# A change to a kernel

A Trainium2 kernel in raw Bass. Each change is traced through the code before it is run; then its result is given, and at the end why.

## The inputs

From the reference program:

~~~python
D_MODEL = 1024
BATCH = 1
SEQ = 256
DEPTH = 2
GRID_W = 64
N_MEM = 256
HEAD_DIM = 64
N_MIX_HEADS = D_MODEL // HEAD_DIM
ML_HEADS = (3 * N_MIX_HEADS) // 8
NA_HEADS = (N_MIX_HEADS - ML_HEADS) // 2
GLA_HEADS = N_MIX_HEADS - ML_HEADS - NA_HEADS
ML_DIM = ML_HEADS * HEAD_DIM
NA_DIM = NA_HEADS * HEAD_DIM
GLA_DK = HEAD_DIM // 2
GLA_KDIM = GLA_HEADS * GLA_DK
GLA_VDIM = GLA_HEADS * HEAD_DIM
D_MIX = ML_DIM + NA_DIM + GLA_VDIM
GLA_RANK = 16
GLA_TAU = 16.0
NA_KH_MAX = 8
NA_KW = 16
ML_CHUNK = 128
GLA_CHUNK = 64
X_HEADS = 4
X_HEAD_DIM = D_MODEL // X_HEADS
D_FF = ((8 * D_MODEL // 3 + 127) // 128) * 128
EPS = 1e-6
IN_SIZES = (ML_DIM, ML_DIM, ML_DIM, ML_DIM, 4 * ML_HEADS,
            NA_DIM, NA_DIM, NA_DIM,
            GLA_KDIM, GLA_KDIM, GLA_VDIM, GLA_VDIM, 2 * GLA_RANK)
IN_COLS = sum(IN_SIZES)
kernel_name = 'hybrid_mlstm_natten_gla_encoder'
~~~

The reference program's inputs, by name, type and shape:

~~~text
x: float32 [1, 256, 1024]
mem: float32 [1, 256, 1024]
mix_norm_g: float32 [2, 1024]
w_in: float32 [2, 1024, 3512]
ml_conv_w: float32 [2, 3, 768]
ml_conv_b: float32 [2, 768]
ml_gate_b: float32 [2, 4, 6]
ml_norm_g: float32 [2, 384]
na_rpb: float32 [2, 5, 15, 31]
gla_a_w2: float32 [2, 2, 16, 160]
gla_a_b: float32 [2, 2, 160]
gla_norm_g: float32 [2, 320]
w_out: float32 [2, 1024, 1024]
xattn_norm_g: float32 [2, 1024]
mem_norm_g: float32 [2, 1024]
w_xq: float32 [2, 1024, 1024]
w_xk: float32 [2, 1024, 1024]
w_xv: float32 [2, 1024, 1024]
w_xo: float32 [2, 1024, 1024]
ffn_norm_g: float32 [2, 1024]
w_up: float32 [2, 1024, 5632]
ffn_conv_w: float32 [2, 3, 2816]
ffn_conv_b: float32 [2, 2816]
w_down: float32 [2, 2816, 1024]
final_norm_g: float32 [1024]
~~~

## The kernel

This version passes the check below. Parts that the changes do not touch are left out, as marked.

~~~python
from contextlib import ExitStack
import concourse.bass as bass
from concourse import mybir
F32 = mybir.dt.float32
F32R = mybir.dt.float32r
ALU = mybir.AluOpType
ACT = mybir.ActivationFunctionType
AX = mybir.AxisListType
P = 128
DM, T, DEPTH = 1024, 256, 2
GW, DH = 64, 64
MLH, NAH, GLH = 6, 5, 5
ML, NA, GK, GV = MLH * DH, NAH * DH, GLH * 32, GLH * DH
TT, KT = T // P, DM // P
# ... lines 15 to 21 left out
FF = 2816
NP = FF // 256
# ... lines 24 to 40 left out
        for half in halves:
# ... lines 42 to 91 left out
def layer_events(l):
    j = []
    def job(name, bank, unit=None, at=l):
        j.append(((at, name), bank, unit and (at, unit)))
# ... lines 96 to 170 left out
        job(f"n3_{i}", 2 + i)
    if l + 1 < DEPTH:
        job("xk0", 0, "xk0", at=l + 1)
    for p in range(NP + 1):
        if p < NP:
            job(f"fa{p}", (6, 0)[p % 2], f"fa{p}")
            if p == 0 and l + 1 == DEPTH:
                job("row", 0)
            job(f"fg{p}", (7, 1)[p % 2], f"fg{p}")
# ... lines 180 to 185 stand in the diff
for _l in range(1, DEPTH):
    NA_FILL[_l] = ((), (4,), (5,), (6,), (), (7,), ())
NA_OUT = (3, 5, 6)
NA_PAIRS = ((0, 1), (2, 3), (4,))
NA_K = range(3, 6)
XATTN = (("xq", 0), ("xq", 1), ("xq", 2), ("xs", 0), ("xs", 1), ("xq_begun", 3), ("xs", 2), ("xq", 3), ("xt", 0), ("xt", 1),
         ("xt", 2), ("xs", 3), ("xo_", 0), ("xo_", 1), ("xo_begun", 2), ("xt", 3), ("xo_", 2), ("xo_", 3))
def layer_drains(l):
    s, v = [], []
    s += ["xk1"] if l else []
# ... lines 196 to 216 left out
    v += [f"ga{i}" for i in (1, 2, 3, 0)] + [f"kv{i}" for i in range(2)]
    s += ["xv0_0"] + [f"go{i}" for i in range(4)] + ["xv0_1"]
    v += ["wo00", "wo01", "wo10", "wo11"]
    s += ["xv1_0", "xv1_1"]
    s += ["xs0", "xs1", "xs2", "xs3"]
    v += ["xq0", "xq1", "xq2", "xq3", "xt0", "xt1", "xt2", "xt3"]
    v += ["xw00", "xw01", "xw10", "xw11"]
    s = [(l, n) for n in s]
    s += [(l + 1, "xk0")] if l + 1 < DEPTH else []
# ... lines 226 to 232 stand in the diff
DONE = {n: i + 1 for i, (n, _, _) in enumerate(EVENTS) if n}
USED = {u: i + 1 for i, (_, _, u) in enumerate(EVENTS) if u}
assert len(USED) == U and len(DONE) == len(JOBS)
DRAIN = {}
for _e, _names in zip("AD", ([x for l in range(DEPTH) for x in layer_drains(l)[i]] for i in range(2))):
    for _i, _n in enumerate(_names):
        DRAIN[_n] = (_e, _i + 1)
BANK = dict(JOBS)
GROUPS = [(l, g) for l in range(DEPTH) for g in ("n1", "mem", "mx", "n2") + (("nmem",) if l + 1 < DEPTH else ()) + ("xo", "n3")]
# ... lines 242 to 250 left out
R_CW, R_CB, R_GB = 40, 58, 64
RA = 68
RB_W, RB_B, RB = 0, 66, 88
# ... lines 254 to 257 left out
def build(nc, a, out):
    with ExitStack() as ctx:
# ... lines 260 to 267 left out
        h = sb("h", [P, TT, DM])
        tmb = sb("tmb", [P, TT, DM])
# ... lines 270 to 287 left out
        fhi = sb("fhi", [P, 2, 2, T], F32R)
        flo = sb("flo", [P, 2, 2, T], F32R)
# ... lines 290 to 304 left out
        with ExitStack() as early:
            xvh = early.enter_context(nc.sbuf_tensor("xvh", [P, TT, DM], F32R))
            xvl = early.enter_context(nc.sbuf_tensor("xvl", [P, TT, DM], F32R))
        xk = sb("xk", [P, KT, T])
        xv = sb("xv", [P, TT, DM])
# ... lines 310 to 332 left out
        ss = sb("ss", [P, TT, 2])
        rt = sb("rt", [P, TT])
# ... lines 335 to 385 left out
        PAIR = {"n1": (xhi, xlo), "mem": (xhi, xlo), "mx": (yhi, ylo), "n2": (yhi, ylo), "nmem": (chi, clo), "prev_nmem": (chi, clo), "xo": (xhi, xlo),
# ... lines 387 to 399 left out
        te_done = sem("te_done")
        mix_lo_ready = sem("mix_lo_ready")
        squared = sem("squared")
        drained = {"A": sem("drained_act"), "D": sem("drained_dve")}
# ... lines 404 to 410 left out
        rstd_ready = sem("rstd_ready")
# ... lines 412 to 464 left out
        fin_ready = [sem(f"fin_ready{t}") for t in range(TT)]
        last_ready = sem("last_ready")
        stored = sem("stored")
        def is_filled(eng, l, name):
            eng.wait_ge(te_done, DONE[l, name])
        def is_used(eng, l, unit):
            eng.wait_ge(te_done, USED[l, unit])
        def is_drained(eng, l, name):
            e, i = DRAIN[l, name]
            eng.wait_ge(drained[e], i)
# ... lines 475 to 497 left out
        def _(sp):
# ... lines 499 to 521 left out
            for gu in range(U):
# ... lines 523 to 541 left out
                if name == "nva" and l == 0:
                    sp.wait_ge(memroot_ready, TT)
                    roots = a["mem_roots"]
                    for t in range(TT):
                        sp.dma_start(bass.AP(roots.tensor, roots.offset + t * P, [[1, P], [1, 1]]), rt[:, t:t + 1]).then_inc(memroot_out, 16)
# ... lines 547 to 621 left out
        def _(pe):
# ... lines 623 to 629 left out
            for l in range(DEPTH):
                def bank(name, *shape):
                    return bank_of(l, name, *shape)
                def free(name, at=l):
                    prev = before(at, name)
                    if prev:
                        is_drained(pe, *prev)
# ... lines 637 to 640 left out
                def split_mm(o, s_hi, s_lo, m_hi, m_lo, first, last):
                    mm(o, s_hi, m_hi, start=first, stop=False, skip_group_check=True)
                    mm(o, s_hi, m_lo, start=False, stop=False, skip_group_check=True)
                    return mm(o, s_lo, m_hi, start=False, stop=last, skip_group_check=True)
# ... lines 645 to 647 left out
                def fm_blocks(name, group, blocks, fresh=False, at=l, stepped=False, halves=0):
# ... lines 649 to 655 left out
                    hi, lo = weights(u, KT)
# ... lines 657 to 724 left out
                def tm_half(unit, half, names, n, group, fresh=False, tokens=(0, 1), ks=range(4), first=0, ends=3):
                    have((l, unit + half))
                    hi, lo = weights((l, unit + half), 4)
                    for t in tokens:
                        if half == "a" and ks[0] == first:
                            free(names[t])
                        for k in ks:
# ... lines 732 to 736 left out
                            way = from_the_end if unit in ("xv1", "xw1") and t == TT - 1 and kk == KT - 1 else (lambda v: v)
                            last = split_mm(way(bank(names[t])[:, 0:n]), x[0][:, s], x[1][:, s],
                                            way(hi[:, k, :]), way(lo[:, k, :]), kk == first, kk == KT - 1)
                        if (half == "b" or t == TT - 1) and k == ends:
                            last.then_inc(te_done, 1)
                def tm_alternating(unit, names, n, group, fresh):
# ... lines 743 to 753 left out
                    last.then_inc(te_done, 1)
# ... lines 755 to 762 left out
                def turn_tokens(group, t, src=tmb):
                    if src is h:
                        is_drained(pe, l, f"xw1{t}")
# ... lines 766 to 768 left out
                    for i in range(4):
                        for k in (i, i + 4):
                            last = nc.tensor.transpose(turned_bank(l, group, k)[:, t * P:(t + 1) * P], src[:, t, k * P:(k + 1) * P], ident[:])
                        if t == TT - 1:
                            last.then_inc(te_done, 1)
# ... lines 774 to 789 left out
                is_drained(pe, l, "mix")
                mm(bank("gp")[0:64, 0:T], perm[:, 0, :], gsb[:, :], start=True, stop=True, skip_group_check=True)
                mm(bank("gp")[64:P, 0:T], perm[:, 1, :], gsb[:, :], start=True, stop=True, skip_group_check=True).then_inc(te_done, 1)
# ... lines 793 to 798 left out
                for z in range(2):
                    for d in range(2):
                        r = slice(GATE_ROWS[z][d], GATE_ROWS[z][d] + 2 * RANK)
                        last = mm(bank(f"z{z}{d}")[:, 0:T], w2[r, :], gaT[r, :], start=True, stop=True, skip_group_check=True)
                        last.then_inc(te_done, 1)
# ... lines 804 to 812 left out
                last.then_inc(te_done, 1)
# ... lines 814 to 817 left out
                last.then_inc(te_done, 1)
                def ml_output(g):
                    is_drained(pe, l, f"mls{g}")
# ... lines 821 to 827 left out
                    last.then_inc(te_done, 1)
                for hh in range(MLH + 1):
                    if hh:
                        ml_output(hh - 1)
                    if hh < MLH and hh % 2 == 0:
# ... lines 833 to 835 left out
                        for jt in range(TT):
                            for x in range(2):
# ... lines 838 to 840 left out
                                if jt:
                                    last.then_inc(te_done, 1)
                    if hh < MLH:
                        fill(ML_FILL[hh])
                is_drained(pe, l, "nk")
                for hh in range(NAH + 2):
                    if hh in NA_OUT:
                        p = NA_OUT.index(hh)
                        is_drained(pe, l, f"nat{NA_PAIRS[p][-1]}")
# ... lines 850 to 857 left out
                        last.then_inc(te_done, 1)
                    if 1 <= hh <= NAH:
# ... lines 860 to 864 left out
                        last.then_inc(te_done, 1)
                    if hh < NAH and hh % 2 == 0:
# ... lines 867 to 869 left out
                        for b in range(4):
                            for n in both:
# ... lines 872 to 874 left out
                                if b == 3:
                                    last.then_inc(te_done, 1)
# ... lines 877 to 894 left out
                last.then_inc(te_done, 1)
# ... lines 896 to 899 left out
                last.then_inc(te_done, 1)
                for i in range(4):
                    free(f"ga{i}")
                for d in range(2):
                    for c in range(NCH):
                        for hh in (0, 1, 2, 3, 4):
# ... lines 906 to 910 left out
                            if (d, c) == (1, NCH - 1) and hh:
                                last.then_inc(te_done, 1)
                is_drained(pe, l, "kt1")
# ... lines 914 to 919 left out
                for j in range(3):
                    for hh in range(GLH):
                        for i in range(2):
# ... lines 923 to 928 left out
                            if j == 2 and hh == GLH - 1:
                                last.then_inc(te_done, 1)
# ... lines 931 to 948 left out
                for hh in (0, 4, 1, 2, 3):
# ... lines 950 to 952 left out
                    if hh:
                        last.then_inc(te_done, 1)
# ... lines 955 to 958 left out
                for i in range(4):
# ... lines 960 to 965 left out
                    last.then_inc(te_done, 1)
# ... lines 967 to 977 left out
                for kind, hh in XATTN:
                    if kind == "xq":
                        fm_alternating(f"xq{hh}", "n2", hh == 0, range(4 if ("xq_begun", hh) in XATTN else 0, KT))
                        continue
                    elif kind == "xq_begun":
                        fm_alternating(f"xq{hh}", "n2", False, range(4))
                        continue
                    elif kind == "xs":
                        pe.wait_ge(xk_lo_ready, 2 * l + hh // 2 + 1)
                        pe.wait_ge(xq_hi_ready, XH * l + hh + 1)
                        free(f"xs{hh}")
                        for i, (q, key) in enumerate(((xq_hi, xhi), (xq_hi, xlo), (xq_lo, xhi))):
                            if q is xq_lo:
                                is_drained(pe, l, f"xq{hh}")
# ... lines 992 to 995 left out
                    elif kind == "xt":
                        pe.wait_ge(xpn_ready, XH * l + hh + 1)
                        free(f"xt{hh}")
# ... lines 999 to 1001 left out
                    else:
# ... lines 1003 to 1005 left out
                        if not begun:
                            free(f"xo_{hh}")
                        for i, (value, share) in enumerate(((xvh, xpth), (xvl, xpth), (xvh, xptl))):
                            if kind == "xo_begun" and i or begun and not i:
                                continue
                            if share is xptl:
                                is_drained(pe, l, f"xt{hh}")
                            for f in range(2):
                                v = slice(hh * XD + f * P, hh * XD + (f + 1) * P)
# ... lines 1015 to 1017 left out
                    if kind != "xo_begun":
                        last.then_inc(te_done, 1)
# ... lines 1020 to 1025 left out
                for i in range(4):
                    free(f"n3_{i}")
                turn_tokens("n3", 0, tmb if l + 1 < DEPTH else h)
                if l + 1 < DEPTH:
                    fm_blocks("xk0", "nmem", [(1, 0, 4)], at=l + 1)
                turn_tokens("n3", 1, tmb if l + 1 < DEPTH else h)
                if l + 1 < DEPTH:
                    fm_blocks("xk0", "nmem", [(1, 4, KT)], at=l + 1)
                for p in range(NP + 1):
                    if p < NP:
                        if p == 0 and l + 1 == DEPTH:
                            fm_turned("fa0", "n3")
                            pe.wait_ge(inverse_ready, TT)
                            free("row")
                            for t in range(TT):
                                last = mm(bank("row")[:, t * P:(t + 1) * P], rt[:, t:t + 1].broadcast_to([P, P]), ident[:], start=True, stop=True,
                                          skip_group_check=True)
                            last.then_inc(te_done, 1)
                            fm_unit("fg0", "n3")
                        else:
                            fm_unit(f"fa{p}", "n3", p == 0)
                            fm_unit(f"fg{p}", "n3", stepped=p == 0)
                    if p:
                        g = p - 1
                        u = l, f"fd{g}"
                        have(u)
                        pe.wait_ge(flo_ready, NP * l + g + 1)
                        hi, lo = weights(u, 2)
# ... lines 1054 to 1060 stand in the diff
                                last = split_mm(way(bank(f"fd_{i}")), fhi[:, g % 2, k, s], flo[:, g % 2, k, s],
                                                way(hi[:, k, n * 512:(n + 1) * 512]), way(lo[:, k, n * 512:(n + 1) * 512]),
                                                g == 0 and k == 0, g == NP - 1 and k == 1)
                            if g == NP - 1 or i == 3:
                                last.then_inc(te_done, 1)
        @block.scalar
        def _(act):
            A = nc.scalar.activation
            nlink = [0]
            def link(ins):
                nlink[0] += 1
                ins.then_inc(act_chain, 1)
                act.wait_ge(act_chain, nlink[0])
            def drain(ins):
                ins.then_inc(drained["A"], 1)
            def table(f):
                A(spare[:, :], eps[:, :], f)
            def square(t, n, junk=tmb):
                c = slice(512 * n, 512 * n + 512)
                link(A(junk[:, t, c], h[:, t, c], ACT.Square, accum_out=ss[:, t, n:n + 1]))
                if n == 0:
                    link(A(ss[:, t, 0:1], ss[:, t, 0:1], ACT.Identity, scale=1.0 / DM, bias=eps[:, :]))
                else:
                    A(rt[:, t:t + 1], ss[:, t, 1:2], ACT.Sqrt, scale=1.0 / DM, bias=ss[:, t, 0:1]).then_inc(rstd_ready, 1)
            def square_all(src, t, junk=tmb):
                link(A(junk[:, t, :], src[:, t, :], ACT.Square, accum_out=ss[:, t, 0:1]))
                A(rt[:, t:t + 1], ss[:, t, 0:1], ACT.Sqrt, scale=1.0 / DM, bias=eps[:, :]).then_inc(rstd_ready, 1)
# ... lines 1088 to 1097 left out
            table(ACT.Sqrt)
# ... lines 1099 to 1101 left out
            A(rt[:, 1:2], ss[:, 1, 0:1], ACT.Sqrt, scale=1.0 / DM, bias=eps[:, :]).then_inc(rstd_ready, 1)
            for l in range(DEPTH):
                pcol = pcols[:, l, :]
                def bank(name, *shape):
                    return bank_of(l, name, *shape)
                def split_hi(unit):
                    hi_upto(l, unit)
                def turned(group, gcol):
                    for k in range(KT):
                        is_filled(act, l, f"{group}_{k % 4}")
                        if k >= 4:
                            lo_is(act, l, group, k - 4)
                        A(PAIR[group][0][:, k, :], turned_bank(l, group, k), ACT.Copy, scale=pcol[:, gcol + k:gcol + k + 1]
                          ).then_inc(xhi_ready, 1)
                def memory_hi(group, at, ks):
                    for k in ks:
                        A(PAIR[group][0][:, k, :], memT[:, k, :], ACT.Copy, scale=pcols[:, at, R_MN + k:R_MN + k + 1]).then_inc(xhi_ready, 1)
                def take_xk(at, j):
                    is_filled(act, at, f"xk{j}")
                    drain(A(xk[:, 2 * j:2 * j + 2, :], bank_of(at, f"xk{j}", 2, T), ACT.Copy))
                def take(nm):
                    is_filled(act, l, nm)
                    b = bank(nm)
                    b2T = bank(nm, 2, T)
                    if nm == "gk":
                        drain(A(gk[:, 0, :], b2T[:, 0, :], ACT.Copy))
                    elif nm == "nq":
                        A(by_column(naq[:, 0, :]), by_row(b2T[:, 0, :]), ACT.Copy, scale=DH ** -0.5)
                        drain(A(by_column(naq[:, 1, :]), by_row(b2T[:, 1, :]), ACT.Copy, scale=DH ** -0.5))
                    elif nm == "nk":
                        drain(A(nak[:, 0:2, :], b2T, ACT.Copy))
                    elif nm[0] == "o":
                        drain(A(eo[:, int(nm[-1]), :], b[:, 0:ML], ACT.Tanh, scale=0.5))
                    elif nm[:2] == "gg":
                        t = int(nm[-1])
                        A(gg[:, t, :], b[:, 0:GV], ACT.Copy)
                        drain(A(eg[:, t, :], b[:, 0:GV], ACT.Tanh, scale=0.5))
                    else:
                        drain(A((nav if nm[:2] == "nv" else gv)[:, int(nm[-1]), :], b[:, 0:GV], ACT.Copy))
# ... lines 1141 to 1144 left out
                else:
                    for t, n in ((0, 0), (0, 1), (1, 0)):
                        is_drained(act, l - 1, f"fd_{2 * n + t}")
                        square(t, n)
                    split_hi("mix")
                    is_drained(act, l - 1, "fd_3")
# ... lines 1151 to 1161 left out
                drain(A(gq[:, 0, :], bank("gq", 2, T)[:, 0, :], ACT.Copy, scale=32 ** -0.5))
                split_hi("nqk4")
                def conv(i):
                    is_filled(act, l, f"qk{i}")
                    for f in range(2):
                        j = 2 * i + f
                        last = A(qk[:, j, :], bank(f"qk{i}", 2, T)[:, f, :], ACT.Identity,
                                 scale=pcol[:, R_CW + 6 + j:R_CW + 7 + j], bias=pcol[:, R_CB + j:R_CB + j + 1])
# ... lines 1170 to 1177 left out
                drain(A(gk[0:32, 1, :], b[64:96, 0:T], ACT.Copy))
# ... lines 1179 to 1185 left out
                drain(A(nak[0:64, 2, :], b[64:128, 0:T], ACT.Copy))
# ... lines 1187 to 1189 left out
                for z in range(2):
                    for d in range(2):
                        is_filled(act, l, f"z{z}{d}")
                        drain(A(zs[:, 2 * d + z, :], bank(f"z{z}{d}")[:, 0:T], ACT.Identity,
                                bias=pcol[:, R_GB + 2 * d + z:R_GB + 2 * d + z + 1]))
# ... lines 1195 to 1202 left out
                A(gE[:, :], gE[:, :], ACT.Ln, bias=ones[0:64, 0:1]).then_inc(gln_ready, 1)
                A(zb, zb, ACT.Ln, bias=ones[:, 0:1]).then_inc(zl_ready, 1)
                conv(2)
                def silu_tanh(i):
                    is_drained(act, l, f"qk{i}")
                    A(qe[:, 2 * i:2 * i + 2, :], qk[:, 2 * i:2 * i + 2, :], ACT.Tanh, scale=0.5).then_inc(tanh_ready, 1)
# ... lines 1209 to 1211 left out
                for t in range(TT):
                    is_filled(act, l, f"v{t}")
                    drain(A(mv[:, t, :, 0:DH], bank(f"v{t}")[:, 0:ML].rearrange("p (h d) -> p h d", d=DH), ACT.Copy))
                split_hi("nk")
                is_drained(act, l, "gt")
# ... lines 1217 to 1220 left out
                for hh in range(MLH + 1):
                    if hh < MLH:
                        if hh:
                            act.wait_ge(decayed_ready, (MLH - 1) * l + hh)
                        else:
                            is_drained(act, l, "mlb0")
                        A(E[:, hh % 2, :], E[:, hh % 2, :], ACT.Exp).then_inc(e_ready, 1)
                    if hh:
                        g = hh - 1
                        is_filled(act, l, f"mlo{g}")
                        drain(A(hraw[:, :, :, g, :], bank(f"mlo{g}")[:, 0:260].rearrange("p (t d e) -> p t d e", t=TT, d=2), ACT.Copy))
                    if hh < MLH:
                        for i, nm in enumerate(ML_FILL[hh]):
# ... lines 1234 to 1237 left out
                            if hh == MLH - 1 and i == 0:
                                act.wait_ge(bc_ready, l + 1)
                                is_drained(act, l, f"mls{hh}")
                                A(b1[:], zc, ACT.Exp, scale=1.0 / 16).then_inc(eb_ready, 1)
                                A(b3[:], zc, ACT.Exp, scale=-1.0 / 16).then_inc(eb_ready, 1)
                            take(nm)
                split_hi("xk2" if l else "xk0")
                for hh in range(NAH + 2):
# ... lines 1246 to 1250 left out
                    if 1 <= hh <= NAH:
                        is_filled(act, l, f"nat{hh - 1}")
                        drain(A(npt[:, (hh - 1) % 2], bank(f"nat{hh - 1}", 4, P)[:, 0:2, :], ACT.Copy))
                    if hh < NAH and hh % 2 == 0:
                        for n in range(hh, min(hh + 2, NAH)):
                            is_drained(act, l, f"nas{n}")
                            for u in range(2):
                                last = A(np_[:, n % 2, u, :], np_[:, n % 2, u, :], ACT.Exp, scale=-1.0,
                                         bias=nmax[:, 2 * n + u:2 * n + u + 1], accum_out=nsum[:, 2 * n + u:2 * n + u + 1])
# ... lines 1260 to 1274 left out
                def head_root(v, i):
                    act.wait_ge(hsum_ready, 2 * l + i)
                    A(v, v, ACT.Sqrt, scale=1.0 / DH, bias=eps[:, :]).then_inc(hroot_ready, 1)
# ... lines 1278 to 1281 left out
                drain(A(xv[:, 0, 0:512], bank("xv0_0"), ACT.Copy))
                for i in range(4):
                    is_filled(act, l, f"go{i}")
                    if i:
                        drain(A(glh[:, :, i, :], bank(f"go{i}")[:, 0:P].rearrange("p (t d) -> p t d", t=TT), ACT.Copy))
                    else:
                        drain(A(glh[:, :, 0:GLH:4, :], bank("go0")[:, 0:2 * P].rearrange("p (g t d) -> p t g d", g=2, t=TT), ACT.Copy))
                split_hi("wo0a")
                is_filled(act, l, "xv0_1")
                drain(A(xv[:, 1, 0:512], bank("xv0_1"), ACT.Copy))
                head_root(hs[:, 12:22], 2)
                split_hi("wo0b")
                for k in MIXED_K:
# ... lines 1295 to 1297 left out
                    r, hi, _ = mixed(k)
                    A(hi, turned_bank(l, "mx", k)[r, :], ACT.Copy, scale=pcol[r, R_MG + k:R_MG + k + 1]).then_inc(xhi_ready, 3 if k == 5 else 1)
                split_hi("wo1b")
                for t in range(TT):
                    is_drained(act, l, f"wo0{t}")
# ... lines 1303 to 1305 left out
                for t in range(TT):
                    is_drained(act, l, f"wo1{t}")
# ... lines 1308 to 1310 left out
                drain(A(xv[:, 0, 512:1024], bank("xv1_0"), ACT.Copy))
                turned("n2", R_XN)
                is_filled(act, l, "xv1_1")
                drain(A(xv[:, 1, 512:1024], bank("xv1_1"), ACT.Copy))
# ... lines 1315 to 1320 left out
                def queries_hi(i):
                    is_filled(act, l, f"xq{i}")
                    A(xq_hi[:, 2 * i:2 * i + 2, :], bank(f"xq{i}", 2, T), ACT.Copy, scale=XD ** -0.5).then_inc(xq_hi_ready, 1)
                def soft(hh):
                    act.wait_ge(xmax_ready, XH * l + hh + 1)
                    for t in range(TT):
                        last = A(xp[:, hh, t, :], bank(f"xs{hh}", TT, T)[:, t, :], ACT.Exp,
                                 bias=nmax[:, 2 * hh + t:2 * hh + t + 1], accum_out=nsum[:, 2 * hh + t:2 * hh + t + 1])
                    drain(last)
# ... lines 1330 to 1332 left out
                def values_hi():
                    act.wait_ge(xk_lo_ready, 2 * l + 2)
                    for t in range(TT):
                        A(xvh[:, t, :], xv[:, t, :], ACT.Copy).then_inc(xv_hi_ready, 1)
                def head_hi(hh):
                    is_filled(act, l, f"xo_{hh}")
# ... lines 1339 to 1366 left out
                table(ACT.Sqrt)
                split_hi("xw1b")
                for t in range(TT):
                    is_drained(act, l, f"xw0{t}")
                    square(t, 0)
# ... lines 1372 to 1374 left out
                for t in range(TT):
                    if t and l + 1 == DEPTH:
                        turned("n3", R_FN)
                    is_drained(act, l, f"xw1{t}")
                    square(t, 1)
# ... lines 1380 to 1383 left out
                for p in range(NP):
                    split_hi(f"fg{p}")
                    split_hi(f"fd{p - 1}" if p else "fa1")
# ... lines 1387 to 1390 left out
                    else:
                        is_filled(act, l, f"fa{p}")
                    for f in range(2):
                        j = 2 * p + f
                        last = A(fy[:, p % 2, f, :], bank(f"fa{p}", 2, T)[:, f, :], ACT.Identity,
                                 scale=pcol[:, RA + RB_W + 22 + j:RA + RB_W + 23 + j], bias=pcol[:, RA + RB_B + j:RA + RB_B + j + 1])
                    last.then_inc(fconv_ready, 1)
                    split_hi((f"fa{p + 1}" if p else "fg1") if p + 1 < NP else f"fd{p}")
                    is_drained(act, l, f"fa{p}")
                    A(fy[:, p % 2], fy[:, p % 2], ACT.Gelu_apprx_tanh).then_inc(gelu_ready, 1)
                    is_drained(act, l, f"fg{p}")
                    A(fhi[:, p % 2], fu[:, p % 2], ACT.Copy).then_inc(fhi_ready, 1)
                table(ACT.Sqrt)
                if l + 1 < DEPTH:
# ... lines 1405 to 1412 stand in the diff
            act.dma_start(out[P:2 * P, 0:512], tmb[:, 1, 0:512]).then_inc(stored, 16)
        @block.vector
        def _(dve):
            V = nc.vector
            ts, tt, stt = V.tensor_scalar, V.tensor_tensor, V.scalar_tensor_tensor
            dve.wait_ge(const_ready, 2)
            for half in range(2):
                q = slice(64 * half, 64 * half + 64)
                V.tensor_copy(unit_row[q, :], ident[q, q])
            nlink = [0]
            def link(ins):
                nlink[0] += 1
                ins.then_inc(dve_chain, 1)
                dve.wait_ge(dve_chain, nlink[0])
            def drain(ins):
                ins.then_inc(drained["D"], 1)
            nroot = [0]
            def root_ready(t):
                nroot[0] += 1
                dve.wait_ge(rstd_ready, nroot[0])
            def inverse_root(t):
                root_ready(t)
                link(V.reciprocal(rt[:, t:t + 1], rt[:, t:t + 1]))
            def normed(t):
                inverse_root(t)
                ts(tmb[:, t, :], h[:, t, :], rt[:, t:t + 1], None, ALU.mult).then_inc(xn_ready, 1)
            nlo = [0]
            def lo_upto(l, unit):
                while nlo[0] <= UNIT[l, unit]:
                    gu = nlo[0]
                    if gu == UNIT[0, "mix"]:
# ... lines 1444 to 1446 left out
                        continue
                    dve.wait_ge(hi_done, gu + 1)
                    tt(weight(wlo, gu), raw[:, gu % RING, 0:SIZE[gu]], weight(whi, gu), ALU.subtract).then_inc(lo_done, 1)
                    nlo[0] += 1
            for l in range(DEPTH):
                pcol = pcols[:, l, :]
                def bank(name, *shape):
                    return bank_of(l, name, *shape)
                def split_lo(unit):
                    lo_upto(l, unit)
                def turned(group, gcol):
                    hi, lo = PAIR[group]
                    for k in range(KT):
                        hi_is(dve, l, group, k)
                        ins = stt(lo[:, k, :], turned_bank(l, group, k), pcol[:, gcol + k:gcol + k + 1], hi[:, k, :],
                                  ALU.mult, ALU.subtract)
                        ins.then_inc(xlo_ready, 1)
                def half_lo(unit, i):
# ... lines 1465 to 1467 left out
                    c = slice(i * SIZE[gu] // 2, (i + 1) * SIZE[gu] // 2)
                    ins = tt(weight(wlo, gu)[:, c], raw[:, gu % RING, c], weight(whi, gu)[:, c], ALU.subtract)
# ... lines 1470 to 1474 left out
                def memory_lo(group, at, ks):
                    hi, lo = PAIR[group]
                    for k in ks:
                        hi_is(dve, l, group, k)
                        stt(lo[:, k, :], memT[:, k, :], pcols[:, at, R_MN + k:R_MN + k + 1], hi[:, k, :], ALU.mult, ALU.subtract
                            ).then_inc(xlo_ready, 1)
                def added(name, n, t):
                    is_filled(dve, l, f"{name}{n}{t}")
                    hh = h[:, t, n * 512:(n + 1) * 512]
                    drain(tt(hh, hh, bank(f"{name}{n}{t}"), ALU.add))
                if l == 0:
                    dve.wait_ge(tok_in[1], 16)
                    V.tensor_tensor_reduce(tmb[:, 1, :], h[:, 1, :], h[:, 1, :], 1.0, 0.0, ALU.mult, ALU.add, ss[:, 1, 0:1]).then_inc(squared, 1)
# ... lines 1488 to 1499 left out
                def conv(i):
# ... lines 1501 to 1510 left out
                    drain(ins)
# ... lines 1512 to 1516 left out
                drain(V.tensor_copy(gF[:, :], bank("gp")[64:P, 0:T]))
                is_drained(dve, l, "gp")
# ... lines 1519 to 1523 left out
                is_drained(dve, l, "z11")
                stt(zb, zs[:], -1.0, zs[:], ALU.mult, ALU.min).then_inc(zb_ready, 1)
                if l == 0:
                    dve.wait_ge(mem_in, 16 * TT)
                    for t in range(TT):
                        root_ready(t)
                        V.reciprocal(rt[:, t:t + 1], rt[:, t:t + 1]).then_inc(memroot_ready, 1)
# ... lines 1531 to 1544 left out
                tt(gsplit[64:128, :], gA[:, :], gsplit[0:64, :], ALU.subtract).then_inc(scan_ready, 1)
                def silu(i):
                    dve.wait_ge(tanh_ready, 3 * l + i + 1)
                    y = qk[:, 2 * i:2 * i + 2, :]
                    stt(y, qe[:, 2 * i:2 * i + 2, :], 1.0, y, ALU.add, ALU.mult).then_inc(qk_ready, 1)
# ... lines 1550 to 1553 left out
                drain(V.tensor_copy(gt[:].rearrange("p t k c -> p (t k) c"), bank("gt", 4, P)[:, :, 0:64]))
                is_drained(dve, l, "gt")
                def decayed():
                    dve.wait_ge(eb_ready, 2 * l + 2)
                    is_drained(dve, l, "gk")
# ... lines 1559 to 1568 left out
                def heads_sum(a, b):
                    is_drained(dve, l, f"mlo{b - 1}")
# ... lines 1571 to 1582 left out
                for hh in range(MLH):
# ... lines 1584 to 1597 left out
                    else:
                        drain(last)
# ... lines 1600 to 1610 left out
                    drain(stt(w[:, 512:768], s[:, 1, :], sc, e[:, 512:768], ALU.mult, ALU.mult))
# ... lines 1612 to 1616 left out
                    if hh == 1:
# ... lines 1618 to 1620 left out
                        V.tensor_tensor_scan(bc[:, 1023:511:-1], reset[:], la[:, 1023:511:-1], 0.0, ALU.mult, ALU.add).then_inc(bc_ready, 1)
                    if hh == 3 and l == 0:
                        dve.wait_ge(memT_in, 16)
                        dve.wait_ge(memrow_in, 16)
                        tt(memT[:], memT[:], memrow.rearrange("p (o t) -> p o t", o=1).broadcast_to([P, KT, T]), ALU.mult).then_inc(memn_ready, 1)
                    if hh == 2:
# ... lines 1627 to 1629 left out
                        tt(bt[:], bt[:], inside, ALU.min).then_inc(bias_ready, 1)
# ... lines 1631 to 1653 left out
                def heads_lo(p):
                    dve.wait_ge(na_hi_ready, 3 * l + p + 1)
                    r = slice(0, 64 * len(NA_PAIRS[p]))
                    drain(tt(by_row(yna_lo[r, p, :]), by_column(bank(f"nao{p}")[r, 0:T]), by_row(yna_hi[r, p, :]), ALU.subtract))
                for hh in range(NAH + 2):
                    if hh < NAH and hh % 2 == 0:
                        if hh == 0:
                            dve.wait_ge(bias_ready, l + 1)
                        for n in range(hh, min(hh + 2, NAH)):
# ... lines 1663 to 1667 left out
                            drain(last)
# ... lines 1669 to 1697 left out
                drain(V.tensor_copy(ktx[:].rearrange("p a b c -> p (a b c)"), bank("kt0")))
                is_filled(dve, l, "kt1")
                drain(V.tensor_copy(kty[:].rearrange("p a b c -> p (a b) c"), bank("kt1", 4, P)[:, :, 0:32]))
                heads_lo(2)
                for i in (1, 2, 3, 0):
# ... lines 1703 to 1706 left out
                    drain(last)
# ... lines 1708 to 1728 left out
                is_drained(dve, l, "go3")
# ... lines 1730 to 1732 left out
                for k in MIXED_K:
                    hi_is(dve, l, "mx", k)
                    r, hi, lo = mixed(k)
# ... lines 1736 to 1750 left out
                def keys_lo(i):
                    dve.wait_ge(xk_hi_ready, 2 * l + i + 1)
                    ks = slice(4 * i, 4 * i + 4)
                    tt(xlo[:, ks, :], xk[:, ks, :], xhi[:, ks, :], ALU.subtract).then_inc(xk_lo_ready, 1)
                def queries_lo(i):
                    dve.wait_ge(xq_hi_ready, 4 * l + i + 1)
                    ks = slice(2 * i, 2 * i + 2)
                    drain(stt(xq_lo[:, ks, :], bank(f"xq{i}", 2, T), XD ** -0.5, xq_hi[:, ks, :], ALU.mult, ALU.subtract))
# ... lines 1759 to 1761 left out
                def shares(g):
                    is_drained(dve, l, f"xs{g}")
# ... lines 1764 to 1767 left out
                def values_lo(t):
                    dve.wait_ge(xv_hi_ready, TT * l + t + 1)
                    tt(xvl[:, t, :], xv[:, t, :], xvh[:, t, :], ALU.subtract).then_inc(xv_lo_ready, 1)
                def turned_lo(hh):
                    dve.wait_ge(xpt_hi_ready, XH * l + hh + 1)
                    drain(tt(xptl[:, hh].rearrange("p a b -> p (a b)"), bank(f"xt{hh}"), xpth[:, hh].rearrange("p a b -> p (a b)"), ALU.subtract))
                def head_lo(hh):
                    hi_is(dve, l, "xo", 2 * hh + 1)
                    tt(xlo[:, 2 * hh:2 * hh + 2, :], bank(f"xo_{hh}", 2, T), xhi[:, 2 * hh:2 * hh + 2, :], ALU.subtract).then_inc(xlo_ready, 2)
# ... lines 1777 to 1820 left out
                if l + 1 == DEPTH:
                    for t in range(TT):
                        root_ready(t)
                        V.reciprocal(rt[:, t:t + 1], rt[:, t:t + 1]).then_inc(inverse_ready, 1)
                def rescale(name):
                    b = bank(name, 2, T)
                    return tt(b, b, row.rearrange("p (o t) -> p o t", o=1).broadcast_to([P, 2, T]), ALU.mult)
                for p in range(NP):
                    split_lo(f"fg{p}")
                    split_lo(f"fd{p - 1}" if p else "fa1")
                    if l + 1 == DEPTH:
                        if p == 0:
                            is_filled(dve, l, "row")
                            drain(V.tensor_copy(row, bank("row")[:, 0:T]))
                            is_drained(dve, l, "row")
                        is_filled(dve, l, f"fa{p}")
                        rescale(f"fa{p}").then_inc(rescaled, 1)
                    dve.wait_ge(fconv_ready, NP * l + p + 1)
                    y = fy[:, p % 2]
                    b = bank(f"fa{p}", 2, T)
                    for f in range(2):
                        c = RA + RB_W + 2 * p + f
                        ins = stt(y[:, f, 1:T], b[:, f, 0:T - 1], pcol[:, c:c + 1], y[:, f, 1:T], ALU.mult, ALU.add)
                    link(ins)
                    for f in range(2):
                        c = RA + RB_W + 44 + 2 * p + f
                        ins = stt(y[:, f, 0:T - 1], b[:, f, 1:T], pcol[:, c:c + 1], y[:, f, 0:T - 1], ALU.mult, ALU.add)
                    drain(ins)
                    split_lo((f"fa{p + 1}" if p else "fg1") if p + 1 < NP else f"fd{p}")
                    dve.wait_ge(gelu_ready, NP * l + p + 1)
                    is_filled(dve, l, f"fg{p}")
                    if l + 1 == DEPTH:
                        link(rescale(f"fg{p}"))
                    drain(tt(fu[:, p % 2], bank(f"fg{p}", 2, T), y, ALU.mult))
                    dve.wait_ge(fhi_ready, NP * l + p + 1)
                    tt(flo[:, p % 2], fu[:, p % 2], fhi[:, p % 2], ALU.subtract).then_inc(flo_ready, 1)
                if l + 1 < DEPTH:
                    lo_upto(l + 1, "gq")
                def with_gain(t, n):
                    c = slice(512 * n, 512 * n + 512)
                    is_drained(dve, l, f"fd_{2 * n + t}")
# ... lines 1862 to 1867 stand in the diff
                    if l + 1 == DEPTH and t == 0:
                        dve.wait_ge(gfin_in, 16)
                        with_gain(0, n).then_inc(gained_ready, 1)
                    elif l + 1 == DEPTH and n == 0:
                        root_ready(0)
                        V.reciprocal(rt[:, 0:1], rt[:, 0:1]).then_inc(gained_ready, 1)
                        dve.wait_ge(gained_ready, 3)
                        ts(tmb[:, 0, 0:512], tmb[:, 0, 0:512], rt[:, 0:1], None, ALU.mult).then_inc(fin_ready[0], 1)
                if l + 1 < DEPTH:
                    normed(0)
# ... lines 1878 to 1884 stand in the diff
                    dve.wait_ge(gained_ready, 5)
                    is_drained(dve, l, "fd_3")
                    stt(tmb[:, 1, 512:1024], h[:, 1, 512:1024], rt[:, 1:2], gfin[:, 512:1024], ALU.mult, ALU.mult).then_inc(fin_ready[1], 1)
_INS = ["x", "mem", "w_in", "ml_gate_b", "gla_a_w2", "w_out", "w_xq", "w_xk", "w_xv", "w_xo", "w_up", "w_down", "final_norm_g"]
def parameter_columns(inputs, np):
    v = np.ones((DEPTH, RA + RB, P), np.float32)
    for name, r, n in (("mix_norm_g", R_MIX, 8), ("xattn_norm_g", R_XN, 8), ("mem_norm_g", R_MN, 8), ("ffn_norm_g", R_FN, 8),
                       ("ml_norm_g", R_MG, 3), ("ml_conv_w", R_CW, 18), ("ml_conv_b", R_CB, 6),
                       ("ffn_conv_w", RA + RB_W, 66), ("ffn_conv_b", RA + RB_B, 22)):
# ... lines 1894 to 1909 left out
def kernel(**inputs):
# ... lines 1911 to 1928 left out
    out = nc.dram_tensor("out", (T, DM), F32, kind="ExternalOutput").ap()
# ... lines 1930 to 1932 left out
~~~

## The check

Each version is built for the chip and then run in the instruction-level simulator with its race detector on. The run must end, and the outputs must be finite and agree with the reference within bounds. A version can fail by a data race, a semaphore race, a deadlock, NaN or inf, wrong values, a read of memory that it has not written, or a refusal by the build. The simulator fills memory that was never written with NaN and refuses most reads of bytes that still belong to an earlier tile.

## Change 1, to the kernel above

~~~diff
--- before.py
+++ after.py
@@ -180,6 +180,8 @@
         if 0 < p < NP:
             used(f"fd{p - 1}")
     for i in (0, 2, 1, 3):
+        if i == 3 and l + 1 == DEPTH:
+            job("fd_3a", 5)
         job(f"fd_{i}", 2 + i, f"fd{NP - 1}" if i == 3 else None)
     return j
 NA_FILL = {0: ((), (0, 1), (2, 3), (4, 5), (6,), (7,), ())}
@@ -226,7 +228,7 @@
     v += ["row"] if l + 1 == DEPTH else []
     for p in range(NP):
         v += [f"fa{p}", f"fg{p}"]
-    v += [f"fd_{i}" for i in (0, 2, 1, 3)]
+    v += [f"fd_{i}" for i in (0, 2, 1)] + (["fd_3a"] if l + 1 == DEPTH else []) + ["fd_3"]
     return s, [(l, n) for n in v]
 EVENTS = [e for l in range(DEPTH) for e in layer_events(l)]
 JOBS = [(n, b) for n, b, _ in EVENTS if n]
@@ -1054,7 +1056,15 @@
                         for i in (0, 2, 1, 3):
                             n, t = i // 2, i % 2
                             if g == 0:
-                                free(f"fd_{i}")
+                                free("fd_3a" if i == 3 and l + 1 == DEPTH else f"fd_{i}")
+                            if i == 3 and g == NP - 1 and l + 1 == DEPTH:
+                                for half in range(2):
+                                    c, w = slice(256 * half, 256 * half + 256), slice(512 + 256 * half, 768 + 256 * half)
+                                    for k in range(2):
+                                        last = split_mm(bank("fd_3")[:, c], fhi[:, g % 2, k, P:T], flo[:, g % 2, k, P:T],
+                                                        hi[:, k, w], lo[:, k, w], False, k == 1)
+                                    last.then_inc(te_done, 1)
+                                continue
                             for k in range(2):
                                 s = slice(t * P, t * P + P)
                                 way = from_the_end if i == 3 and k == 1 else (lambda v: v)
@@ -1405,8 +1415,16 @@
                     hi_upto(l + 1, "xk1")
             for t in range(TT):
                 for n in range(2):
-                    is_drained(act, DEPTH - 1, f"fd_{2 * n + t}")
-                    square(t, n, xv)
+                    if t and n:
+                        is_drained(act, DEPTH - 1, "fd_3a")
+                        link(A(xv[:, 1, 512:768], h[:, 1, 512:768], ACT.Square, accum_out=ss[:, 1, 1:2]))
+                        link(A(ss[:, 1, 0:1], ss[:, 1, 1:2], ACT.Identity, scale=1.0 / DM, bias=ss[:, 1, 0:1]))
+                        is_drained(act, DEPTH - 1, "fd_3")
+                        link(A(xv[:, 1, 768:1024], h[:, 1, 768:1024], ACT.Square, accum_out=ss[:, 1, 1:2]))
+                        A(rt[:, 1:2], ss[:, 1, 1:2], ACT.Sqrt, scale=1.0 / DM, bias=ss[:, 1, 0:1]).then_inc(rstd_ready, 1)
+                    else:
+                        is_drained(act, DEPTH - 1, f"fd_{2 * n + t}")
+                        square(t, n, xv)
             act.wait_ge(gained_ready, 5)
             A(tmb[:, 1, 0:512], tmb[:, 1, 0:512], ACT.Copy, scale=rt[:, 1:2]).then_inc(last_ready, 1)
             act.wait_ge(last_ready, 1)
@@ -1862,6 +1880,13 @@
                     return tt(tmb[:, t, c], h[:, t, c], gfin[:, c], ALU.mult)
                 for i in (0, 2, 1, 3):
                     n, t = i // 2, i % 2
+                    if i == 3 and l + 1 == DEPTH:
+                        is_filled(dve, l, "fd_3a")
+                        drain(tt(h[:, 1, 512:768], h[:, 1, 512:768], bank("fd_3")[:, 0:256], ALU.add))
+                        ts(tmb[:, 0, 512:1024], tmb[:, 0, 512:1024], rt[:, 0:1], None, ALU.mult).then_inc(fin_ready[0], 1)
+                        is_filled(dve, l, "fd_3")
+                        drain(tt(h[:, 1, 768:1024], h[:, 1, 768:1024], bank("fd_3")[:, 256:512], ALU.add))
+                        continue
                     is_filled(dve, l, f"fd_{i}")
                     hh = h[:, t, n * 512:(n + 1) * 512]
                     drain(tt(hh, hh, bank(f"fd_{i}"), ALU.add))
@@ -1878,7 +1903,6 @@
                     lo_upto(l + 1, "mix")
                     normed(1)
                 else:
-                    ts(tmb[:, 0, 512:1024], tmb[:, 0, 512:1024], rt[:, 0:1], None, ALU.mult).then_inc(fin_ready[0], 1)
                     with_gain(1, 0).then_inc(gained_ready, 1)
                     root_ready(1)
                     V.reciprocal(rt[:, 1:2], rt[:, 1:2]).then_inc(gained_ready, 1)
~~~

### Trace

1. The diff by hunk.
 - `layer_events`: a job `fd_3a` on bank 5 before `fd_3`, last layer only.
 - `layer_drains`: `fd_3a` enters the DVE list between `fd_1` and `fd_3`, last layer only.
 - PE: `free("fd_3a")` replaces `free("fd_3")` at g = 0. At g = NP-1 = 10, i = 3, the output goes in two 256-column halves, each with its own `te_done` increment.
 - ACT: the square of `h[:, 1, 512:1024]` becomes two squares with a folding Identity; touches `xv`, `ss`, `rt`.
 - DVE: two adds from bank 5, with the scaling of `tmb[:, 0, 512:1024]` moved between them; the old copy of that `ts` is removed.

2. Event order against PE order. With DEPTH = 2 this concerns l = 1. The final events are fd_0, fd_2, fd_1, fd_3a, fd_3. PE at g = 10 walks i = 0, 2, 1, 3. Under `if g == NP - 1 or i == 3`, each of i = 0, 2, 1 gives one increment; the new branch gives one per half and then `continue`. That is five increments for five events. At g = 0 to 9 only i = 3 increments, matching `used(f"fd{p - 1}")`. Names are unique, so `len(DONE) == len(JOBS)` holds, and `len(USED)` is untouched because `fd_3a` carries no unit. The counts agree.

3. Does `free` still guard bank 5 at g = 0? `free(name)` waits for the drain of the job before it on that bank. `fd_3a` is now the first of the pair, so its predecessor is what used to precede `fd_3`. Asking for `fd_3` would have waited on `fd_3a`, which is drained only at the end. The renamed argument avoids that hang. The body of `before` is left out, but its use here fits.

4. Accumulation. At g = 0, k = 0 the whole-width matmul starts the group: `g == 0 and k == 0`. The two halves at g = 10 pass `False` for first, so columns 0:256 and 256:512 add to the ten earlier partial sums. The slices are `c` = 0:256 with `w` = 512:768, then 256:512 with 768:1024: the same columns as n = 1 before. Tokens are `P:T`, which is t = 1. Only the reversed walk of `from_the_end` is dropped, and that did not choose different elements. Values are right if nothing collides.

5. ACT arithmetic. `square(1, 0)` leaves `ss[:, 1, 0:1]` = s0/DM + eps, through `link`. The new lines put the sum over 512:768 in `ss[:, 1, 1:2]`, add it over DM to `ss[:, 1, 0:1]`, overwrite `ss[:, 1, 1:2]` with the sum over 768:1024, and take Sqrt with that bias. Each producer is wrapped in `link`, which waits on `act_chain` before the next instruction, so the same-engine reads are ordered. One `rstd_ready` increment remains, as in `square` for n = 1. ACT reads `h` 512:768 after `fd_3a` is drained, while DVE may be writing 768:1024: disjoint SBUF bytes.

6. The moved `ts` on `tmb[:, 0, 512:1024]`. It needs the reciprocal of `rt[:, 0:1]` and the gained data. Order is i = 0, 2, 1: `with_gain` increments `gained_ready` to 1 and 2; at i = 1 the reciprocal takes it to 3, and `dve.wait_ge(gained_ready, 3)` comes before the first `ts`. The moved one sits after that wait on the same queue. `with_gain(1, 0)` and the later reciprocal then make 4 and 5, so both waits for 5 can be met. `fin_ready[0]` still receives two increments from DVE in the same order. The SP store lines are left out; the printed counts are unchanged.

7. Can it deadlock? DVE at i = 1 waits for `root_ready(0)`, which ACT gives after fd_0 and fd_2 are drained; both are earlier on DVE. DVE's fd_3a add waits only on PE. ACT's later waits on fd_3a and fd_3 are met by DVE adds that need nothing further from ACT. PE waits for neither new drain. No cycle shows.

8. Who is in bank 5 between the two `te_done` increments? The first half ends with `last.then_inc(te_done, 1)` on its final matmul. PE then goes directly into the second half: k = 0, 1, three matmuls each, six matmuls of 256 columns, all writing `bank("fd_3")[:, 256:512]`. No `is_drained` or other wait stands in the loop over `half`. On the other side, `is_filled(dve, l, "fd_3a")` is met by that first increment, after which `tt(h[:, 1, 512:768], ..., bank("fd_3")[:, 0:256], ALU.add)` reads PSUM. `fd_3a` is declared on bank 5, and `2 + i` with i = 3 is also 5. Both accesses cover all 128 partitions.

9. Do disjoint columns make that safe? The Trainium skill's PSUM page says no: a TensorE write and a VectorE read in the same bank and quadrant at once collide even at disjoint columns. The hardware does not stall; it raises an error and colliding readers mostly get wrong data. Its rule is to guard by bank and quadrant, not address. 256 fp32 columns are 1 KiB, so both halves lie in one 2 KiB bank.

10. Could some line keep them apart after all? DVE could be late: before its wait it performs the fd_1 add, `root_ready(0)`, a reciprocal and a `ts`. Being late is timing, not order: the only semaphore from PE that DVE sees before the read is the fd_3a count, and PE sees nothing from DVE. So the read and the six writes are unordered on every schedule. The unchanged code treats the bank as the unit: ACT's `turned` has `if k >= 4: lo_is(act, l, group, k - 4)` before it reads k, where k and k - 4 are both announced by one `{group}_{k % 4}` fill, so even two readers of one bank are kept apart. The old `fd_3` had one increment after all its matmuls, then the read.

11. The second add. `is_filled(dve, l, "fd_3")` follows PE's last matmul into bank 5, so that read is clean. Its operands are one PSUM input and one SBUF input, which is legal for the engine; fp32 offsets of 0 and 1024 bytes are aligned. `h[:, 1, 768:1024]` had no other writer in flight.

12. Weighing. Counters, accumulation, the norm arithmetic and the moved `ts` hold. The fault is step 8: DVE reading columns 0:256 of bank 5 while PE, ordered by nothing, still writes columns 256:512 of that bank. The forecast is that the race detector reports a PSUM bank conflict on bank 5 in the last layer. The remaining doubt is whether it judges by bank or by bytes.

Verdict before the run: it fails with a data race (chance of passing: 12 in 100).

### Result

The version failed with a data race.

~~~text
PsumBankConflict: PSUM bank conflict (core 0): DVE READ(bank5) and the earlier PE WRITE(bank5) both use PSUM bank 5, partitions 0-31, and nothing orders them: the earlier instruction is PE instruction #5977 and engine DVE is only synchronized with PE instructions through #5971.
Prior Instruction I-7225 :  PE Matmult out=[dt.float32@bank5_set+256:[[512, 128], [1, 256]]] in=[dt.float32r@whi_set+6144:[[6528, 128], [1, 256]], dt.float32r@flo_set+384:[[1024, 128], [1, 128]]] start_tensor_calc=False stop_tensor_calc=True tile_size=(128, 128) tile_position=(0, 0)  update:S[te_done]++1
Current Instruction I-10065 : DVE TensorTensor wait:S[te_done]>=317 out=[dt.float32@h_set+1536:[[2048, 128], [1, 256]]] in=[dt.float32@h_set+1536:[[2048, 128], [1, 256]], dt.float32@bank5_set:[[512, 128], [1, 256]]] op=AluOpType.add  update:S[drained_dve]++1
~~~

## Trying a fix

Steps 8 and 9 found this fault. PE #5977 (I-7225) is the second half's closing matmul at `bank5+256`; DVE's add I-10065 waits for `te_done` 317, which covers PE only through #5971. The six later matmuls share bank 5, so the second half needs another bank.

~~~diff
--- before.py
+++ after.py
@@ -183,5 +183,5 @@
         if i == 3 and l + 1 == DEPTH:
             job("fd_3a", 5)
-        job(f"fd_{i}", 2 + i, f"fd{NP - 1}" if i == 3 else None)
+        job(f"fd_{i}", 0 if i == 3 and l + 1 == DEPTH else 2 + i, f"fd{NP - 1}" if i == 3 else None)
     return j
 NA_FILL = {0: ((), (0, 1), (2, 3), (4, 5), (6,), (7,), ())}
@@ -1056,12 +1056,15 @@
                         for i in (0, 2, 1, 3):
                             n, t = i // 2, i % 2
+                            sum_name = "fd_3a" if i == 3 and l + 1 == DEPTH else f"fd_{i}"
                             if g == 0:
-                                free("fd_3a" if i == 3 and l + 1 == DEPTH else f"fd_{i}")
+                                free(sum_name)
                             if i == 3 and g == NP - 1 and l + 1 == DEPTH:
                                 for half in range(2):
-                                    c, w = slice(256 * half, 256 * half + 256), slice(512 + 256 * half, 768 + 256 * half)
+                                    w = slice(512 + 256 * half, 768 + 256 * half)
+                                    if half:
+                                        free("fd_3")
                                     for k in range(2):
-                                        last = split_mm(bank("fd_3")[:, c], fhi[:, g % 2, k, P:T], flo[:, g % 2, k, P:T],
-                                                        hi[:, k, w], lo[:, k, w], False, k == 1)
+                                        last = split_mm(bank("fd_3" if half else "fd_3a")[:, 0:256], fhi[:, g % 2, k, P:T], flo[:, g % 2, k, P:T],
+                                                        hi[:, k, w], lo[:, k, w], half == 1 and k == 0, k == 1)
                                     last.then_inc(te_done, 1)
                                 continue
@@ -1069,5 +1072,5 @@
                                 s = slice(t * P, t * P + P)
                                 way = from_the_end if i == 3 and k == 1 else (lambda v: v)
-                                last = split_mm(way(bank(f"fd_{i}")), fhi[:, g % 2, k, s], flo[:, g % 2, k, s],
+                                last = split_mm(way(bank(sum_name)), fhi[:, g % 2, k, s], flo[:, g % 2, k, s],
                                                 way(hi[:, k, n * 512:(n + 1) * 512]), way(lo[:, k, n * 512:(n + 1) * 512]),
                                                 g == 0 and k == 0, g == NP - 1 and k == 1)
@@ -1883,8 +1886,9 @@
                     if i == 3 and l + 1 == DEPTH:
                         is_filled(dve, l, "fd_3a")
-                        drain(tt(h[:, 1, 512:768], h[:, 1, 512:768], bank("fd_3")[:, 0:256], ALU.add))
+                        drain(tt(h[:, 1, 512:1024], h[:, 1, 512:1024], bank("fd_3a"), ALU.add))
                         ts(tmb[:, 0, 512:1024], tmb[:, 0, 512:1024], rt[:, 0:1], None, ALU.mult).then_inc(fin_ready[0], 1)
                         is_filled(dve, l, "fd_3")
-                        drain(tt(h[:, 1, 768:1024], h[:, 1, 768:1024], bank("fd_3")[:, 256:512], ALU.add))
+                        is_drained(dve, l, "fd_3a")
+                        drain(tt(h[:, 1, 768:1024], h[:, 1, 768:1024], bank("fd_3")[:, 0:256], ALU.add))
                         continue
                     is_filled(dve, l, f"fd_{i}")
~~~

PE's last product for columns 768:1024 starts afresh in bank 0 after `fa9` is drained, while DVE empties bank 5 and adds the older partial sums. The new `is_drained` orders DVE's two writes to `h`. Event and drain counts stay equal. The remaining risk is a left-out helper that assumes `fd_3` in bank 5, or a check on reading columns whose group had no closing flag; both look unlikely. Chance of passing: 86 in 100.

The patched version passed the check.

The pass confirms the hunks together: the bank move, the fresh second group and the whole-bank add; no chip ran it. The new `is_drained(dve, l, "fd_3a")` was not tested alone. It cures the fault and keeps the early first half, but columns 768:1024 of `h` take two adds, one for each partial sum, and ACT's first square waits for a 512-column add, not 256. Another bank was not the only way: a wait on PE for the drain of `fd_3a` before the second half would also have ordered the two accesses (not run). The forecast's `fa9` rests on the left-out `before`; the printed bank list agrees.

## Why change 1 failed

The deciding rule comes from a skill page, and the checker applies it: PSUM is guarded per bank and quadrant, so a TensorE write and a VectorE read need an order between them even in disjoint columns. By that page a chip would raise an error and colliding reads would mostly return wrong data if the accesses overlap (not run). Before the change, `fd_3` had one final increment after all its matmuls, which ordered the whole bank ahead of DVE's read.

The trace in hindsight. Steps 8 and 9 decided the case, and both hold: no wait stands in the loop over `half`, and the two halves share one 2 KiB bank. The result settles the doubt in step 12, since the two accesses that the checker rejected share no bytes. Step 3 leaned on the left-out body of `before`, and step 10's comparison with `turned` on the left-out `turned_bank`; neither carries the finding. Step 10's "PE sees nothing from DVE" is too broad: PE waits for `flo_ready` at g = 10, but DVE raises it before its `fd` adds, so it does not order the second half's writes against the read. The trace named no second fault, and none showed when the patched version ran.

To carry over. When a matmul result is split so that a reader may start on the first part early, check whether TensorE still writes the other part in the same PSUM bank and quadrants after the increment, with nothing ordering those writes against the read; separate columns give no protection.
